# A change to a kernel

A Trainium2 kernel in raw Bass for eight cores. Each change is traced through the code before it is run; then its result is given, and at the end why.

## The inputs

From the reference program:

~~~python
D_MODEL = 2048
BATCH = 8
SEQ = 2048
DEPTH = 1
SSM_WIDTH = D_MODEL // 2
SSM_GROUP = 16
SSM_GROUPS = SSM_WIDTH // SSM_GROUP
SSM_STATE = 64
DT_MIN = 1e-3
DT_MAX = 1e-1
CONV_WIDTH = D_MODEL // 2
CONV_K = 3
D_FF = 5504
EPS = 1e-6
IN_COLS = SSM_WIDTH + 3 * CONV_WIDTH + 2 * D_MODEL
kernel_name = "hybrid_s5_shortconv_macaron_block"
def setup_inputs(seed: int = 0) -> dict:
    key = jax.random.key(seed)
    ks = jax.random.split(key, 32)
    f32 = jnp.float32
    D, F, W, CW, G, N, C = D_MODEL, D_FF, SSM_WIDTH, CONV_WIDTH, SSM_GROUPS, SSM_STATE, SSM_GROUP
    def nrm(k, shape, scale):
        return jax.random.normal(k, shape, f32) * scale
    def gain(k, n):
        return 1.0 + 0.02 * jax.random.normal(k, (n,), f32)
    return {
        "x": jax.random.normal(ks[0], (BATCH, SEQ, D), f32),
        "ffn1_norm": gain(ks[1], D),
        "ffn1_w_gate": nrm(ks[2], (D, F), D ** -0.5),
        "ffn1_w_up": nrm(ks[3], (D, F), D ** -0.5),
        "ffn1_w_down": nrm(ks[4], (F, D), F ** -0.5),
        "mix_norm": gain(ks[5], D),
        "w_in": nrm(ks[6], (D, IN_COLS), D ** -0.5),
        "ssm_lambda_re": -0.5 + 0.01 * jax.random.normal(ks[7], (G, N), f32),
        "ssm_lambda_im": math.pi * jnp.broadcast_to(jnp.arange(N, dtype=f32), (G, N))
                         + 0.01 * jax.random.normal(ks[8], (G, N), f32),
        "ssm_log_dt": jax.random.uniform(ks[9], (G,), f32, math.log(DT_MIN), math.log(DT_MAX)),
        "ssm_b_re": nrm(ks[10], (G, N, C), (2 * C) ** -0.5),
        "ssm_b_im": nrm(ks[11], (G, N, C), (2 * C) ** -0.5),
        "ssm_c_re": nrm(ks[12], (G, C, N), N ** -0.5),
        "ssm_c_im": nrm(ks[13], (G, C, N), N ** -0.5),
        "ssm_d": nrm(ks[14], (W,), 1.0),
        "ssm_w_glu": nrm(ks[15], (W, W), W ** -0.5),
        "ssm_b_glu": nrm(ks[16], (W,), 0.01),
        "ssm_w_out": nrm(ks[17], (W, D), W ** -0.5),
        "conv_w": nrm(ks[18], (CONV_K, CW), CONV_K ** -0.5),
        "conv_b": nrm(ks[19], (CW,), 0.01),
        "conv_w_out": nrm(ks[20], (CW, D), CW ** -0.5),
        "w_o": nrm(ks[21], (D, D), D ** -0.5),
        "ffn2_norm": gain(ks[22], D),
        "ffn2_w_gate": nrm(ks[23], (D, F), D ** -0.5),
        "ffn2_w_up": nrm(ks[24], (D, F), D ** -0.5),
        "ffn2_w_down": nrm(ks[25], (F, D), F ** -0.5),
        "final_norm": gain(ks[26], D),
    }
~~~

## The kernel

This version passes the check below. Parts that the changes do not touch are left out, as marked.

~~~python
import numpy as np
import concourse.bass as bass
import concourse.mybir as mybir
from concourse.bass_utils import run_bass_kernel_spmd
F32 = mybir.dt.float32
BF16 = mybir.dt.bfloat16
AF = mybir.ActivationFunctionType
ALU = mybir.AluOpType
D = 2048
S = 2048
FF = 5504
NF = FF // 128
CH = 1024
NCH = S // CH
NT = CH // 128
L = 8
NM = CH // L
W = 1024
G = 64
TWO_PI = float(2 * np.pi)
MAGIC = 12582912.0
class T:
# ... lines 23 to 33 left out
    def __init__(self, off, size, tiles):
        self.off = off
        self.size = size
        self.tiles = tiles
        self.dead = False
class Prog:
    ENG = ("pe", "act", "dve", "pool", "sp")
    EPOCH = 30000
# ... lines 42 to 49 left out
    def newsem(self, name):
        h = self.nc.alloc_semaphore(name=name)
        self.sems.append(h)
        return len(self.sems) - 1
    def _engev(self, e):
        if self.esem[e] is None or self.ecnt[e] >= self.EPOCH:
            self.esem[e] = self.newsem(f"s_{e}_{len(self.sems)}")
            self.ecnt[e] = 0
        self.ecnt[e] += 1
        return (self.esem[e], self.ecnt[e])
    def _waits(self, eng, reads, writes):
        evs = {}
        for t in reads:
# ... lines 63 to 74 left out
        for s, v in evs.items():
# ... lines 76 to 79 left out
            seen[s] = v
            waits.append((s, v))
        return waits
    def _commit(self, ev, reads, writes):
# ... lines 84 to 87 left out
        for t in reads:
            if t.r.get(s, 0) < v:
                t.r[s] = v
    def op(self, eng, fn, reads=(), writes=()):
        waits = self._waits(eng, reads, writes)
        ev = self._engev(eng)
        self.q[eng].append((waits, fn, (ev[0], 1)))
        self._commit(ev, reads, writes)
        return ev
    def dma(self, eng, fn, reads=(), writes=(), sem_tile=None):
        waits = self._waits(eng, reads, writes)
        st = sem_tile if sem_tile is not None else (writes[0] if writes else reads[0])
        if st.name not in self.dsems:
            self.dsems[st.name] = [self.newsem(f"d_{st.name}"), 0]
        rec = self.dsems[st.name]
        rec[1] += 16
        ev = (rec[0], rec[1])
        self.q[eng].append((waits, fn, (rec[0], 16)))
        self._commit(ev, reads, writes)
        return ev
    def wait_all(self, eng, evs):
        waits = []
        seen = self.seen[eng]
        for s, v in evs:
            if seen.get(s, 0) >= v:
                continue
            seen[s] = v
            waits.append((s, v))
        self.q[eng].append((waits, None, None))
    def emit(self):
        sems = self.sems
        with self.nc.Block() as block:
            def mk(e):
                def body(eng):
                    for waits, fn, inc in self.q[e]:
                        for s, v in waits:
                            eng.wait_ge(sems[s], v)
                        if fn is not None:
                            ins = fn(eng)
# ... lines 127 to 134 left out
C_G1, C_GM, C_G2, C_CW, C_CB, C_SD, C_BG, C_SC2PI = 0, 16, 32, 48, 72, 80, 88, 96
WT = 2048
NB = 16
SWB = 4 * 192 + 4 * 128 + 4 * 256
TBM = NM + 1
def build():
    nc = bass.Bass("TRN2", target_bir_lowering=False)
    P = Prog(nc)
    def din(name, shape, dt=F32):
        return nc.dram_tensor(name, list(shape), dt, kind="ExternalInput").ap()
    def dscr(name, shape, dt):
        return nc.dram_tensor(name, list(shape), dt, kind="Internal").ap()
# ... lines 147 to 163 left out
    iota_d = din("iota", [128, TBM])
    out = nc.dram_tensor("out", [S, D], F32, kind="ExternalOutput").ap()
# ... lines 166 to 171 left out
    x_t = x.rearrange("(c m j) d -> c j m d", c=NCH, j=L)
    out_t = out.rearrange("(c m j) d -> c j m d", c=NCH, j=L)
    Thd = [[T(None, f"hd{i}_{j}") for j in range(4)] for i in range(2 * NT)]
    T_I = [T(None, f"swI{q}") for q in range(8)]
    T_O = [T(None, f"swO{q}") for q in range(8)]
    T_Tp = T(None, "swT")
    T_TAB = [T(None, f"tabd{b}") for b in range(NB)]
# ... lines 179 to 181 left out
    SBB = (nc.sbuf_base + 63) // 64 * 64
    SBE = nc.sbuf_usable_end
    fence = nc.sbuf_tensor("fence", [128, SBE - SBB - 64], mybir.dt.uint8).__enter__()
    handles = {}
    regions = []
    def alloc(name, shape, dt, off, subs=1):
        n = 1
        for s_ in shape[1:]:
            n *= s_
        nbytes = n * (2 if dt == BF16 else 4)
        assert off % 32 == 0 and SBB + off + nbytes <= SBE, (name, off, nbytes)
        key = (name, off, tuple(shape), dt)
        if key not in handles:
            nm = name.rstrip("0123456789_")
            handles[key] = nc.alloc_sbuf_tensor_at(nm, list(shape), dt, offset=SBB + off)
        h = handles[key]
        deps = {}
        keep = []
        for r in regions:
            if r.off < off + nbytes and off < r.off + r.size:
                r.dead = True
                for o in r.tiles:
                    if o.w is not None and deps.get(o.w[0], 0) < o.w[1]:
                        deps[o.w[0]] = o.w[1]
                    for s_, v in o.r.items():
                        if deps.get(s_, 0) < v:
                            deps[s_] = v
                if r.off >= off and r.off + r.size <= off + nbytes:
                    continue
            keep.append(r)
        tiles = [T(h, name if subs == 1 else f"{name}.{i}") for i in range(subs)]
        for t in tiles:
            t.r = dict(deps)
        reg = Region(off, nbytes, tiles)
        for t in tiles:
            t.reg = reg
        keep.append(reg)
        regions[:] = keep
        return tiles[0] if subs == 1 else (h, tiles)
    pb = []
    for i in range(8):
        t = nc.psum_tensor(f"pb{i}", [128, 512], F32).__enter__()
        pb.append(T(t, f"pb{i}"))
    NSLOT = 7
    O_UT = [0, 32768]
    O_RING = 65536
    O_C = O_RING + NSLOT * 4096
    O_VEC, O_IDB, O_CST, O_STAT, O_SM, O_ZC = O_C, O_C + 512, O_C + 768, O_C + 832, O_C + 1088, O_C + 1088 + 7 * 256
    O_A = O_ZC + 64
    assert O_A % 32 == 0
    O_ACT = O_A
    O_SG = O_A + NF * 2048
    O_XQ = O_SG + 4096
    O_HROW = O_XQ + 4096
    O_RES = [O_HROW + 8192 + 2048 * i for i in range(4)] + [O_HROW + 2048 * i for i in range(4)]
    ring = [alloc(f"ring{i}", [128, WT], BF16, O_RING + 4096 * i) for i in range(NSLOT)]
    vec = alloc("vecs", [128, 128], F32, O_VEC)
    identb = alloc("identb", [128, 128], BF16, O_IDB)
    cst = alloc("cst", [128, 4], F32, O_CST)
    stat_h, Tstat = alloc("stat", [128, 64], F32, O_STAT, subs=4)
    sm_h, Tsm = alloc("small", [128, 7, G], F32, O_SM, subs=7)
    I_R, I_INIT, I_LAST, I_COSL, I_SINL, I_T6, I_T7 = range(7)
    zc_h, Tzc = alloc("zcar", [128, 8, 2], F32, O_ZC, subs=8)
    def smv(i):
        return sm_h[:, i, :]
    def col(c):
        return vec.ap[:, c:c + 1]
    class WS:
        def __init__(self):
            self.loads = []
            self.issued = 0
            self.cur = 0
            self.rel = 0
        def add(self, src, n=WT):
            self.loads.append((src, n))
        def pump(self):
            while self.issued < len(self.loads) and self.issued < self.rel + NSLOT:
                src, n = self.loads[self.issued]
                t = ring[self.issued % NSLOT]
                P.dma("pool", lambda e, t=t, src=src, n=n: e.dma_start(out=t.ap[:, 0:n], in_=src, max_dma_last_dim=8192), writes=[t])
                self.issued += 1
        def get(self):
            self.pump()
            t = ring[self.cur % NSLOT]
            assert self.cur < self.issued
            self.cur += 1
            return t
        def done(self, n=1):
            self.rel += n
            self.pump()
    ws = WS()
    DCH = [(k, min(4, NF - k)) for k in range(0, NF, 4)]
# ... lines 274 to 303 left out
    side = []
    def tick(n=1):
        for _ in range(n):
            for g in list(side):
                try:
                    next(g)
                except StopIteration:
                    side.remove(g)
    def drain_side():
        while side:
            tick()
    class Rot:
        def __init__(self, banks):
            self.banks = banks
            self.k = 0
        def next(self):
            b = pb[self.banks[self.k % len(self.banks)]]
            self.k += 1
            return b
    uT = [None, None]
    def new_uT(c):
        uT[c] = alloc(f"uT{c}", [128, 16, CH], BF16, O_UT[c], subs=NT)
    def rstd_ops(k, col0=0):
        st = Tstat[k]
        b = 16 * k
        P.op("act", lambda e: e.activation(out=stat_h[:, b + 1:b + 2], in_=stat_h[:, b:b + 1], func=AF.Sqrt, scale=1.0 / D, bias=cst.ap[:, 0:1]),
             reads=[st, cst], writes=[st])
        P.op("dve", lambda e: e.reciprocal(out=stat_h[:, b + 2:b + 3], in_=stat_h[:, b + 1:b + 2]), reads=[st], writes=[st])
        return stat_h[:, b + 2:b + 3]
    ncnt = [0]
    def hsrc(c, i, src, c0=0, cw=D):
        if src == "x":
            return x_t[c, i][:, c0:c0 + cw], []
        r0 = (c * NT + i) * 128
        return h_d[r0:r0 + 128, c0:c0 + cw], Thd[c * NT + i][c0 // 512:(c0 + cw) // 512]
    def norm_gen(c, src, gcol0, gap=2, first=False):
        new_uT(c)
        uh, ut = uT[c]
        for i in range(NT):
            if first and i % 2:
                hr = alloc("hrowb", [128, D], F32, O_HROW + 8192)
            else:
                hr = alloc("hrow", [128, D], F32, O_HROW)
            ap, rd = hsrc(c, i, src)
            P.dma("sp", lambda e, hr=hr, ap=ap: e.dma_start(out=hr.ap[:], in_=ap), reads=rd, writes=[hr])
            for _ in range(gap):
                yield
            xq = alloc("xqb" if first and i % 2 else "xq", [128, D], BF16, O_SG if first and i % 2 else O_XQ)
            k = ncnt[0] % 4
            ncnt[0] += 1
            st = Tstat[k]
            if first and i % 2 == 0:
                P.op("dve", lambda e, hr=hr, xq=xq, k=k: e.scalar_tensor_tensor(out=xq.ap[:], in0=hr.ap[:], scalar=1.0, in1=hr.ap[:], op0=ALU.mult, op1=ALU.mult,
                                                                               accum_out=stat_h[:, 16 * k:16 * k + 1]),
                     reads=[hr], writes=[xq, st])
            else:
                P.op("act", lambda e, hr=hr, xq=xq, k=k: e.activation(out=xq.ap[:], in_=hr.ap[:], func=AF.Square, accum_out=stat_h[:, 16 * k:16 * k + 1]),
                     reads=[hr], writes=[xq, st])
            rs = rstd_ops(k)
            P.op("act", lambda e, hr=hr, xq=xq, rs=rs: e.activation(out=xq.ap[:], in_=hr.ap[:], func=AF.Copy, scale=rs), reads=[hr, st], writes=[xq])
            for _ in range(gap):
                yield
            for half in range(2):
                bank = pb[6 + half]
                pv = bank.ap[:].bitcast(BF16)
                for q in range(8):
                    kc = half * 8 + q
                    P.op("pe", lambda e, pv=pv, q=q, kc=kc, xq=xq: e.transpose(pv[:, q * 128:(q + 1) * 128], xq.ap[:, kc * 128:(kc + 1) * 128], identb.ap[:]),
                         reads=[xq, identb], writes=[bank])
                g0 = gcol0 + half * 8
                P.op("dve", lambda e, pv=pv, half=half, i=i, g0=g0: e.tensor_tensor(
                        out=uh[:, half * 8:(half + 1) * 8, i * 128:(i + 1) * 128],
                        in0=pv.rearrange("p (k m) -> p k m", k=8),
                        in1=vec.ap[:, g0:g0 + 8].unsqueeze(2).broadcast_to([128, 8, 128]), op=ALU.mult),
                     reads=[bank, vec], writes=[ut[i]])
            if gap:
                yield
    def mm_group(bank, wt, wofs, rhs, n, rd):
        for kc in range(n):
            P.op("pe", lambda e, kc=kc: e.matmul(bank.ap[:], wt.ap[:, wofs + kc * 128:wofs + (kc + 1) * 128], rhs(kc), start=(kc == 0), stop=(kc == n - 1)),
                 reads=[wt] + rd(kc), writes=[bank])
    def u_rhs(c, h):
        uh, ut = uT[c]
        return (lambda kc: uh[:, kc, h * 512:(h + 1) * 512]), (lambda kc: ut[4 * h:4 * h + 4])
    out_evs = []
    def down(c, nf, chunks, lhs, res_src, scale, final=False):
        hfin = []
        if final:
            gf = alloc("gfin", [128, D], F32, O_SG)
            P.dma("sp", lambda e: e.dma_start(out=gf.ap[:], in_=gfin_d), writes=[gf])
            for i in range(NT):
                hfin.append(alloc(f"hfin{i}", [128, D], F32, 8192 * i))
            stf_h, Tstf = alloc("statf", [128, 64], F32, O_STAT, subs=NT)
        for j in range(4):
            res = []
            for i in range(NT):
                t = alloc(f"res{i}", [128, 512], F32, O_RES[i])
                ap, rd = hsrc(c, i, res_src, j * 512, 512)
                P.dma("sp", lambda e, t=t, ap=ap: e.dma_start(out=t.ap[:], in_=ap), reads=rd, writes=[t])
                res.append(t)
            for ck, (f0, n) in enumerate(chunks):
                wt = ws.get()
                for i in range(NT):
                    for q in range(n):
                        f = f0 + q
                        la, lt = lhs(f)
                        P.op("pe", lambda e, i=i, q=q, la=la, f=f, wt=wt: e.matmul(pb[i].ap[:], la[:, i * 128:(i + 1) * 128], wt.ap[:, q * 512:(q + 1) * 512],
                                                                               start=(f == 0), stop=(f == nf - 1)),
                             reads=lt + [wt], writes=[pb[i]])
                    if ck == len(chunks) - 1:
                        t = res[i]
                        if final:
                            hf = hfin[i]
                            dst = hf.ap[:, j * 512:(j + 1) * 512]
                            P.op("dve", lambda e, i=i, t=t, dst=dst: e.scalar_tensor_tensor(out=dst, in0=pb[i].ap[:], scalar=scale, in1=t.ap[:], op0=ALU.mult, op1=ALU.add),
                                 reads=[pb[i], t], writes=[hf])
                            P.op("act", lambda e, dst=dst, t=t, i=i, j=j: e.activation(out=t.ap[:], in_=dst, func=AF.Square, accum_out=stf_h[:, 8 * i + j:8 * i + j + 1]),
                                 reads=[hf], writes=[t, Tstf[i]])
                            if j == 3:
                                b = 8 * i
                                st = Tstf[i]
                                P.op("dve", lambda e, b=b: e.reduce_sum(out=stf_h[:, b + 4:b + 5], in_=stf_h[:, b:b + 4], axis=mybir.AxisListType.X), reads=[st], writes=[st])
                                P.op("act", lambda e, b=b: e.activation(out=stf_h[:, b + 5:b + 6], in_=stf_h[:, b + 4:b + 5], func=AF.Sqrt, scale=1.0 / D, bias=cst.ap[:, 0:1]),
                                     reads=[st, cst], writes=[st])
                                P.op("dve", lambda e, b=b: e.reciprocal(out=stf_h[:, b + 6:b + 7], in_=stf_h[:, b + 5:b + 6]), reads=[st], writes=[st])
                                rs = stf_h[:, b + 6:b + 7]
                                P.op("dve", lambda e, hf=hf, rs=rs: e.scalar_tensor_tensor(out=hf.ap[:], in0=hf.ap[:], scalar=rs, in1=gf.ap[:], op0=ALU.mult, op1=ALU.mult),
                                     reads=[hf, st, gf], writes=[hf])
                                ev = P.dma("sp", lambda e, hf=hf, i=i: e.dma_start(out=out_t[c, i], in_=hf.ap[:]), reads=[hf], sem_tile=hf)
                                out_evs.append(ev)
                        else:
                            P.op("dve", lambda e, i=i, t=t: e.scalar_tensor_tensor(out=t.ap[:], in0=pb[i].ap[:], scalar=scale, in1=t.ap[:], op0=ALU.mult, op1=ALU.add),
                                 reads=[pb[i], t], writes=[t])
                            r0 = (c * NT + i) * 128
                            P.dma("sp", lambda e, t=t, r0=r0, j=j: e.dma_start(out=h_d[r0:r0 + 128, j * 512:(j + 1) * 512], in_=t.ap[:]),
                                  reads=[t], writes=[Thd[c * NT + i][j]], sem_tile=t)
                ws.done()
    def ffn(c, res_src, lead=0, final=False):
        sg = None
        rot = Rot([0, 1, 2, 3])
        act = [None] * NF
        cnt = 0
        seq = [(f, h) for h in range(2) for f in range(lead)] + [(f, h) for f in range(lead, NF) for h in range(2)]
        slots = {}
        left = {}
        for (f, h) in seq:
            if f not in slots:
                slots[f] = (ws.get(), ws.get())
                left[f] = 2
                act[f] = alloc(f"act{f}", [128, CH], BF16, O_ACT + 2048 * f, subs=2)
            rhs, rd = u_rhs(c, h)
            bg, bu = rot.next(), rot.next()
            mm_group(bg, slots[f][0], 0, rhs, 16, rd)
            tick()
            mm_group(bu, slots[f][1], 0, rhs, 16, rd)
            if sg is None and (lead == 0 or f >= lead):
                sg = [alloc(f"sg{i}", [128, 512], F32, O_SG + 2048 * i) for i in range(2)]
            if sg is not None:
                s_ = sg[cnt % 2]
            else:
                s_ = alloc(f"sgx{cnt % 2}", [128, 512], F32, O_ACT + 2048 * (NF - 4 + cnt % 2))
            P.op("act", lambda e, s_=s_, bg=bg: e.activation(out=s_.ap[:], in_=bg.ap[:], func=AF.Silu), reads=[bg], writes=[s_])
            ah, at = act[f]
            P.op("dve", lambda e, s_=s_, bu=bu, ah=ah, h=h: e.tensor_tensor(out=ah[:, h * 512:(h + 1) * 512], in0=bu.ap[:], in1=s_.ap[:], op=ALU.mult),
                 reads=[bu, s_], writes=[at[h]])
            cnt += 1
            left[f] -= 1
            if left[f] == 0:
                ws.done(2)
            tick()
        drain_side()
        down(c, NF, DCH, lambda f: (act[f][0], act[f][1]), res_src, 0.5, final=final)
    def mixer(c):
        o = O_A
        ya_h, Tya = alloc("ya", [128, 8, CH], BF16, o, subs=16)
        yb_h, Tyb = alloc("yb", [128, 8, CH], BF16, o + 16384, subs=16)
        o += 32768
        O_M2 = o
        def bufs(name, shape, dt, n):
            nonlocal o
            sz = 1
            for s_ in shape[1:]:
                sz *= s_
            sz = (sz * (2 if dt == BF16 else 4) + 31) // 32 * 32
# ... lines 488 to 495 left out
        SW = bufs("SW", [128, SWB], BF16, 2)
        TB = bufs("TB", [128, 2, 4, TBM], F32, 2)
        a1 = bufs("a1_", [128, 4, NM], F32, 2)
        a2 = bufs("a2_", [128, 4, NM], F32, 1)
        Z = bufs("Z", [128, 4, TBM], F32, 2)
# ... lines 501 to 528 left out
                        P.dma("sp", lambda e, tb=tb, r0=r0: e.dma_start(out=vb_d[r0:r0 + 128, :], in_=tb.ap[:]), reads=[tb], writes=[T_vb[cb]], sem_tile=tb)
                        P.dma("sp", lambda e, t=t, r0=r0: e.dma_start(out=v_d[r0:r0 + 128, :], in_=t.ap[:]), reads=[t], writes=[T_v[cb]], sem_tile=t)
# ... lines 531 to 611 left out
            P.dma("sp", lambda e: e.dma_start(out=dst, in_=ys.ap[:]), reads=[ys], writes=[T_y[b]], sem_tile=ys)
        def eld(cb):
            r0 = cb * 128
            P.dma("sp", lambda e: e.dma_start(out=v32.ap[:], in_=v_d[r0:r0 + 128, :]), reads=[T_v[cb]], writes=[v32])
            P.dma("sp", lambda e: e.dma_start(out=yre.ap[:], in_=y_d[r0:r0 + 128, :]), reads=[T_y[2 * cb], T_y[2 * cb + 1]], writes=[yre])
# ... lines 617 to 625 left out
        def at(u, fn):
            todo.setdefault(u, []).append(fn)
# ... lines 628 to 654 left out
        def gate(wt, h, q):
            bk = rot2.next()
            rhs, rd = u_rhs(c, h)
            mm_group(bk, wt, 0, rhs, 16, rd)
            t = sab[q][h]
            P.op("act", lambda e: e.activation(out=t.ap[:], in_=bk.ap[:], func=AF.Sigmoid), reads=[bk], writes=[t])
            tick()
# ... lines 662 to 668 left out
        def merge(i, h):
            mh, mt = mg[i]
            sa, sb_ = sab[0][h], sab[1][h]
            P.op("dve", lambda e: e.tensor_tensor(out=mh[:, h * 512:(h + 1) * 512], in0=sa.ap[:], in1=sb_.ap[:], op=ALU.add), reads=[sa, sb_], writes=[mt[h]])
# ... lines 673 to 714 left out
        down(c, 16, [(k, 4) for k in range(0, 16, 4)], lambda f: (mg[f][0], mg[f][1]), "h", 1.0)
    def final_gen(c):
        gf = alloc("gfin", [128, D], F32, O_UT[0])
        P.dma("sp", lambda e: e.dma_start(out=gf.ap[:], in_=gfin_d), writes=[gf])
        for i in range(NT):
# ... lines 720 to 728 left out
            P.op("act", lambda e, hr=hr, xq=xq, k=k: e.activation(out=xq.ap[:], in_=hr.ap[:], func=AF.Square, accum_out=stat_h[:, 16 * k:16 * k + 1]),
                 reads=[hr], writes=[xq, st])
            rs = rstd_ops(k)
            yield
            P.op("dve", lambda e, hr=hr, rs=rs: e.scalar_tensor_tensor(out=hr.ap[:], in0=hr.ap[:], scalar=rs, in1=gf.ap[:], op0=ALU.mult, op1=ALU.mult),
                 reads=[hr, st, gf], writes=[hr])
            ev = P.dma("sp", lambda e, hr=hr, i=i: e.dma_start(out=out_t[c, i], in_=hr.ap[:]), reads=[hr], sem_tile=hr)
            out_evs.append(ev)
            yield
            yield
    def setup_gen():
        O_S = O_UT[1]
        O_H = O_ACT + 26 * 2048
        ho = [O_H]
        def hb(name, shape):
            n = 4
            for s_ in shape[1:]:
                n *= s_
            t = alloc(name, shape, F32, ho[0])
            ho[0] += (n + 31) // 32 * 32
            assert ho[0] <= O_ACT + (NF - 4) * 2048
            return t
        def dve(fn, rd, wr):
            P.op("dve", fn, reads=rd, writes=wr)
        def tt(o, a, b, op, rd, wr):
            P.op("dve", lambda e: e.tensor_tensor(out=o, in0=a, in1=b, op=op), reads=rd, writes=wr)
        def ts(o, a, s1, s2, op0, op1, rd, wr):
            P.op("dve", lambda e: e.tensor_scalar(out=o, in0=a, scalar1=s1, scalar2=s2, op0=op0, op1=op1), reads=rd, writes=wr)
        lam = hb("lam_s", [128, 3, G])
        iota = hb("iota_s", [128, TBM])
        P.dma("sp", lambda e: e.dma_start(out=lam.ap[:], in_=lam_d), writes=[lam])
        P.dma("sp", lambda e: e.dma_start(out=iota.ap[:], in_=iota_d), writes=[iota])
        dve(lambda e: e.memset(smv(I_INIT), 0.0), [], [Tsm[I_INIT]])
        yield
        dt = hb("dt_s", [128, G])
        ld_ = hb("ld_s", [128, G])
        th = hb("th_s", [128, G])
        ph = hb("ph_s", [128, G])
        t0 = hb("t0_s", [128, G])
        t1 = hb("t1_s", [128, G])
        t2 = hb("t2_s", [128, G])
        fre = hb("fre_s", [128, G])
        fim = hb("fim_s", [128, G])
        E9 = hb("E9", [128, 9, G])
        q9 = hb("q9", [128, 2, 9, G])
        P9 = hb("P9", [128, 2, 9, G])
        lre, lim, ldt = lam.ap[:, 0, :], lam.ap[:, 1, :], lam.ap[:, 2, :]
        P.op("act", lambda e: e.activation(out=dt.ap[:], in_=ldt, func=AF.Exp), reads=[lam], writes=[dt])
        ts(lre, lre, -1e-4, None, ALU.min, ALU.bypass, [lam], [lam])
        tt(ld_.ap[:], lre, dt.ap[:], ALU.mult, [lam, dt], [ld_])
        dve(lambda e: e.scalar_tensor_tensor(out=th.ap[:], in0=lim, scalar=1.0 / TWO_PI, in1=dt.ap[:], op0=ALU.mult, op1=ALU.mult), [lam, dt], [th])
        tt(E9.ap[:], ld_.ap[:].unsqueeze(1).broadcast_to([128, 9, G]), iota.ap[:, 0:9].unsqueeze(2).broadcast_to([128, 9, G]), ALU.mult, [ld_, iota], [E9])
        P.op("act", lambda e: e.activation(out=E9.ap[:], in_=E9.ap[:], func=AF.Exp), reads=[E9], writes=[E9])
        P.op("act", lambda e: e.activation(out=smv(I_R), in_=E9.ap[:, 8, :], func=AF.Copy), reads=[E9], writes=[Tsm[I_R]])
        tt(q9.ap[:, 1], th.ap[:].unsqueeze(1).broadcast_to([128, 9, G]), iota.ap[:, 0:9].unsqueeze(2).broadcast_to([128, 9, G]), ALU.mult, [th, iota], [q9])
        ts(q9.ap[:, 0], q9.ap[:, 1], 0.25, None, ALU.add, ALU.bypass, [q9], [q9])
        q9f = q9.ap[:].rearrange("p a b c -> p (a b c)")
# ... lines 786 to 795 left out
        for (dst, add) in ((I_COSL, 0.25), (I_SINL, 0.0)):
# ... lines 797 to 804 left out
        dve(lambda e: e.reciprocal(out=t0.ap[:], in_=t0.ap[:]), [t0], [t0])
        ts(t1.ap[:], are, -1.0, None, ALU.add, ALU.bypass, [P9], [t1])
        tt(fre.ap[:], t1.ap[:], lre, ALU.mult, [t1, lam], [fre])
        tt(t2.ap[:], aim, lim, ALU.mult, [P9, lam], [t2])
        tt(fre.ap[:], fre.ap[:], t2.ap[:], ALU.add, [fre, t2], [fre])
        tt(fre.ap[:], fre.ap[:], t0.ap[:], ALU.mult, [fre, t0], [fre])
        tt(fim.ap[:], aim, lre, ALU.mult, [P9, lam], [fim])
        tt(t2.ap[:], t1.ap[:], lim, ALU.mult, [t1, lam], [t2])
        tt(fim.ap[:], fim.ap[:], t2.ap[:], ALU.subtract, [fim, t2], [fim])
        tt(fim.ap[:], fim.ap[:], t0.ap[:], ALU.mult, [fim, t0], [fim])
        yield
        Q9 = hb("Q9", [128, 4, 9, G])
        fb = [t.ap[:].unsqueeze(1).broadcast_to([128, 9, G]) for t in (fre, fim)]
        tt(Q9.ap[:, 0], P9.ap[:, 0], fb[0], ALU.mult, [P9, fre], [Q9])
        tt(Q9.ap[:, 2], P9.ap[:, 1], fb[1], ALU.mult, [P9, fim], [Q9])
        tt(Q9.ap[:, 0], Q9.ap[:, 0], Q9.ap[:, 2], ALU.subtract, [Q9], [Q9])
        tt(Q9.ap[:, 1], P9.ap[:, 0], fb[1], ALU.mult, [P9, fim], [Q9])
        tt(Q9.ap[:, 2], P9.ap[:, 1], fb[0], ALU.mult, [P9, fre], [Q9])
        tt(Q9.ap[:, 1], Q9.ap[:, 1], Q9.ap[:, 2], ALU.add, [Q9], [Q9])
        ts(Q9.ap[:, 2:4], Q9.ap[:, 0:2], -1.0, None, ALU.mult, ALU.bypass, [Q9], [Q9])
        yield
        lo, hi = slice(0, 64), slice(64, 128)
        so = [O_S]
        def sb_(name, shape, dt_=F32):
            n = 4 if dt_ == F32 else 2
            for s_ in shape[1:]:
                n *= s_
            t = alloc(name, shape, dt_, so[0])
            so[0] += (n + 31) // 32 * 32
            assert so[0] <= O_S + 32768, name
            return t
        def cp(dst, src, rd, wr):
            P.op("dve", lambda e: e.tensor_copy(out=dst, in_=src), reads=rd, writes=wr)
        CK = sb_("CK", [128, G, 16])
# ... lines 839 to 856 left out
        Osb = sb_("Osb", [128, 4, 2, 16, 8], BF16)
        tmp2 = sb_("stmp2", [128, 4, 16, 8])
        for b in range(NB):
            gs = slice(4 * b, 4 * b + 4)
            for v in range(2):
                def cf(k):
                    return coef[k].ap[:, 1:9, gs].rearrange("p e g -> p g e").unsqueeze(2).broadcast_to([128, 4, 16, 8])
                def cc(k):
                    return Ct.ap[:, gs, k, :].unsqueeze(3).broadcast_to([128, 4, 16, 8])
                tt(tmp1.ap[:], cc(0), cf(2 * v), ALU.mult, [Ct, coef[2 * v]], [tmp1])
                tt(tmp2.ap[:], cc(1), cf(2 * v + 1), ALU.mult, [Ct, coef[2 * v + 1]], [tmp2])
                tt(Osb.ap[:, :, v], tmp1.ap[:], tmp2.ap[:], ALU.add, [tmp1, tmp2], [Osb])
            P.dma("sp", lambda e, b=b: e.dma_start(out=SW_d[:, b, 1280:2304], in_=Osb.ap[:].rearrange("p g v c j -> p (g v c j)")),
                  reads=[Osb], writes=[T_O[b // 2]], sem_tile=Osb)
            yield
        so[0] = base1
        Bt = sb_("Bt_s", [128, G, 2, 16])
        idf = sb_("ident_f", [128, 128])
        aP = sb_("aP", [128, 8, G])
        bP = sb_("bP", [128, 8, G])
        P.dma("sp", lambda e: e.dma_start(out=Bt.ap[:], in_=Bt_d), writes=[Bt])
        P.dma("sp", lambda e: e.dma_start(out=idf.ap[:], in_=ident_d), writes=[idf])
        cp(aP.ap[lo], P9.ap[lo, 0, 0:8], [P9], [aP])
        cp(aP.ap[hi], P9.ap[hi, 1, 0:8], [P9], [aP])
        ts(bP.ap[lo], P9.ap[lo, 1, 0:8], -1.0, None, ALU.mult, ALU.bypass, [P9], [bP])
        cp(bP.ap[hi], P9.ap[hi, 0, 0:8], [P9], [bP])
        yield
        yield
        Bp = sb_("Bp", [128, 4, 16, 8])
        bt2 = sb_("bt2", [128, 4, 16, 8])
        Isb = sb_("Isb", [128, 4, 192], BF16)
        for b in range(NB):
            gs = slice(4 * b, 4 * b + 4)
            def pf(t):
                return t.ap[:, ::-1, gs].rearrange("p e g -> p g e").unsqueeze(2).broadcast_to([128, 4, 16, 8])
            def bc(k):
                return Bt.ap[:, gs, k, :].unsqueeze(3).broadcast_to([128, 4, 16, 8])
            tt(Bp.ap[:], bc(0), pf(aP), ALU.mult, [Bt, aP], [Bp])
            tt(bt2.ap[:], bc(1), pf(bP), ALU.mult, [Bt, bP], [bt2])
            tt(Bp.ap[:], Bp.ap[:], bt2.ap[:], ALU.add, [Bp, bt2], [Bp])
            yield
            for g in range(4):
                bg = Bp.ap[:, g].rearrange("p c j -> p (c j)")
                P.op("pe", lambda e, g=g, bg=bg: e.transpose(pb[4].ap[:, g * 128:(g + 1) * 128], bg, idf.ap[:]), reads=[Bp, idf], writes=[pb[4]])
            for g in range(4):
                bg = Bp.ap[:, g].rearrange("p c j -> p (c j)")
                P.op("pe", lambda e, g=g, bg=bg, b=b: e.matmul(pb[5].ap[:, g * 16:(g + 1) * 16], bg, CK.ap[:, 4 * b + g, :], start=True, stop=True), reads=[Bp, CK], writes=[pb[5]])
            pv = pb[4].ap[:].rearrange("p (g s) -> p g s", g=4)
            P.op("act", lambda e, pv=pv: e.activation(out=Isb.ap[:, :, 0:128], in_=pv, func=AF.Copy), reads=[pb[4]], writes=[Isb])
            P.op("act", lambda e, pv=pv: e.activation(out=Isb.ap[:, :, 128:192], in_=pv[:, :, 0:64], func=AF.Copy), reads=[pb[4]], writes=[Isb])
            P.op("act", lambda e, b=b: e.activation(out=Kraw.ap[:, 4 * b:4 * b + 4, :], in_=pb[5].ap[:, 0:64].rearrange("p (g c) -> p g c", g=4), func=AF.Copy), reads=[pb[5]], writes=[Kraw])
            P.dma("sp", lambda e, b=b: e.dma_start(out=SW_d[:, b, 0:768], in_=Isb.ap[:].rearrange("p g s -> p (g s)")),
                  reads=[Isb], writes=[T_I[b // 2]], sem_tile=Isb)
            yield
        so[0] = base1
        shf = sb_("shf", [128, L, 128])
        Tsb = sb_("Tsb", [128, G, 16, 8], BF16)
        shb = sb_("shb", [128, L, 128], BF16)
        P.dma("sp", lambda e: e.dma_start(out=shf.ap[:], in_=shift_d), writes=[shf])
        yield
        cp(shb.ap[:], shf.ap[:], [shf], [shb])
        yield
        for j in range(L):
            for hf in range(2):
                bk = pb[4 + hf]
                gs = slice(32 * hf, 32 * hf + 32)
                P.op("pe", lambda e, j=j, bk=bk, gs=gs: e.matmul(bk.ap[:], shb.ap[:, j, :], Kraw.ap[:, gs, :].rearrange("p g c -> p (g c)"), start=True, stop=True),
                     reads=[shb, Kraw], writes=[bk])
                P.op("act", lambda e, j=j, bk=bk, gs=gs: e.activation(out=Tsb.ap[:, gs, :, j], in_=bk.ap[:].rearrange("p (g c) -> p g c", g=32), func=AF.Copy),
                     reads=[bk], writes=[Tsb])
            yield
        P.dma("sp", lambda e: e.dma_start(out=SW_d[:, :, 768:1280], in_=Tsb.ap[:].rearrange("p (b g) c j -> p b (g c j)", b=NB)), reads=[Tsb], writes=[T_Tp], sem_tile=Tsb)
        so[0] = O_S
        tq = [sb_(f"tq{k}", [128, 2, 4, TBM]) for k in range(2)]
        tr = sb_("tr", [128, 2, 4, TBM])
        trf = tr.ap[:].rearrange("p a g m -> p (a g m)")
        for b in range(NB):
            q_ = tq[b % 2]
            qf = q_.ap[:].rearrange("p a g m -> p (a g m)")
            gs = slice(4 * b, 4 * b + 4)
            tt(q_.ap[:, 1], iota.ap[:].unsqueeze(1).broadcast_to([128, 4, TBM]), ph.ap[:, gs].unsqueeze(2).broadcast_to([128, 4, TBM]), ALU.mult, [iota, ph], [q_])
            ts(q_.ap[:, 0], q_.ap[:, 1], 0.25, None, ALU.add, ALU.bypass, [q_], [q_])
            ts(trf, qf, MAGIC, MAGIC, ALU.add, ALU.subtract, [q_], [tr])
            tt(qf, qf, trf, ALU.subtract, [q_, tr], [q_])
            P.op("act", lambda e, q_=q_: e.activation(out=q_.ap[:, 0], in_=q_.ap[:, 0], func=AF.Sin, scale=TWO_PI), reads=[q_], writes=[q_])
            P.op("act", lambda e, q_=q_: e.activation(out=q_.ap[:, 1], in_=q_.ap[:, 1], func=AF.Sin, scale=col(C_SC2PI)), reads=[q_, vec], writes=[q_])
            P.dma("sp", lambda e, q_=q_, b=b: e.dma_start(out=TAB_d[:, b], in_=q_.ap[:]), reads=[q_], writes=[T_TAB[b]], sem_tile=q_)
            yield
    def seq(*gens):
        for g in gens:
            for _ in g():
                yield
    idf0 = alloc("idf0", [128, 128], F32, O_HROW + 8192 + 7168 - 512)
    P.dma("sp", lambda e: e.dma_start(out=idf0.ap[:], in_=ident_d), writes=[idf0])
    P.dma("sp", lambda e: e.dma_start(out=vec.ap[:], in_=vec_d), writes=[vec])
    P.op("act", lambda e: e.activation(out=identb.ap[:], in_=idf0.ap[:], func=AF.Copy), reads=[idf0], writes=[identb])
    P.op("dve", lambda e: e.memset(cst.ap[:, 0:1], 1e-6), writes=[cst])
    ws.pump()
    for _ in norm_gen(0, "x", C_G1, gap=0, first=True):
        pass
    side.append(seq(lambda: setup_gen(), lambda: norm_gen(1, "x", C_G1)))
    ffn(0, "x", lead=3)
    side.append(norm_gen(0, "h", C_GM))
    ffn(1, "x")
    new_m = norm_gen(1, "h", C_GM)
    side.append(new_m)
    mixer(0)
    side.append(norm_gen(0, "h", C_G2))
    mixer(1)
    side.append(norm_gen(1, "h", C_G2))
    ffn(0, "h")
    side.append(final_gen(0))
    ffn(1, "h", final=True)
# ... lines 970 to 974 left out
    def cols(v, n):
        return np.ascontiguousarray(np.asarray(v, f32).reshape(n, 128).T)
    def tilesA(w, m=128):
        k, n = w.shape
        return np.ascontiguousarray(w.reshape(k // 128, 128, n // m, m).transpose(2, 1, 0, 3).reshape(n // m, 128, (k // 128) * m))
    vec = np.zeros((128, 128), f32)
# ... lines 981 to 1036 left out
        vec=vec, gfin=gfin, lam=lam, Bt=Bt, Ct=Ct, ident=np.eye(128, dtype=f32), perm=perm, shift=shift,
        iota=np.ascontiguousarray(np.broadcast_to(np.arange(TBM, dtype=f32), (128, TBM))),
# ... lines 1039 to 1045 left out
_NC_CACHE = {}
# ... lines 1047 to 1059 left out
def kernel(**inputs):
    return run(inputs, 8).astype(np.float32)
~~~

## The check

Each version is built for the chip and then run in the instruction-level simulator with its race detector on. The run must end, and the outputs must be finite and agree with the reference within bounds. A version can fail by a data race, a semaphore race, a deadlock, NaN or inf, wrong values, a read of memory that it has not written, or a refusal by the build. The simulator fills memory that was never written with NaN and refuses most reads of bytes that still belong to an earlier tile.

## Change 1, to the kernel above

~~~diff
--- before.py
+++ after.py
@@ -229,6 +229,7 @@
     O_VEC, O_IDB, O_CST, O_STAT, O_SM, O_ZC = O_C, O_C + 512, O_C + 768, O_C + 832, O_C + 1088, O_C + 1088 + 7 * 256
     O_A = O_ZC + 64
     assert O_A % 32 == 0
+    O_KEEP = O_A + NF * 2048 + 4096 + 4096 + 16384
     O_ACT = O_A
     O_SG = O_A + NF * 2048
     O_XQ = O_SG + 4096
@@ -336,48 +337,88 @@
             return x_t[c, i][:, c0:c0 + cw], []
         r0 = (c * NT + i) * 128
         return h_d[r0:r0 + 128, c0:c0 + cw], Thd[c * NT + i][c0 // 512:(c0 + cw) // 512]
-    def norm_gen(c, src, gcol0, gap=2, first=False):
+    def sqsum(eng, hr, xq, k):
+        st = Tstat[k]
+        if eng == "dve":
+            P.op("dve", lambda e: e.scalar_tensor_tensor(out=xq.ap[:], in0=hr.ap[:], scalar=1.0, in1=hr.ap[:], op0=ALU.mult, op1=ALU.mult,
+                                                         accum_out=stat_h[:, 16 * k:16 * k + 1]),
+                 reads=[hr], writes=[xq, st])
+        else:
+            P.op("act", lambda e: e.activation(out=xq.ap[:], in_=hr.ap[:], func=AF.Square, accum_out=stat_h[:, 16 * k:16 * k + 1]),
+                 reads=[hr], writes=[xq, st])
+    def scale_rows(hr, xq, k):
+        rs = rstd_ops(k)
+        P.op("act", lambda e: e.activation(out=xq.ap[:], in_=hr.ap[:], func=AF.Copy, scale=rs), reads=[hr, Tstat[k]], writes=[xq])
+    def to_uT(c, i, xq, gcol0, half):
+        uh, ut = uT[c]
+        bank = pb[6 + half]
+        pv = bank.ap[:].bitcast(BF16)
+        for q in range(8):
+            kc = half * 8 + q
+            P.op("pe", lambda e, q=q, kc=kc: e.transpose(pv[:, q * 128:(q + 1) * 128], xq.ap[:, kc * 128:(kc + 1) * 128], identb.ap[:]),
+                 reads=[xq, identb], writes=[bank])
+        g0 = gcol0 + half * 8
+        P.op("dve", lambda e: e.tensor_tensor(out=uh[:, half * 8:(half + 1) * 8, i * 128:(i + 1) * 128],
+                                              in0=pv.rearrange("p (k m) -> p k m", k=8),
+                                              in1=vec.ap[:, g0:g0 + 8].unsqueeze(2).broadcast_to([128, 8, 128]), op=ALU.mult),
+             reads=[bank, vec], writes=[ut[i]])
+    def next_stat():
+        ncnt[0] += 1
+        return (ncnt[0] - 1) % 4
+    def norm_gen(c, src, gcol0, gap=2):
         new_uT(c)
-        uh, ut = uT[c]
         for i in range(NT):
-            if first and i % 2:
-                hr = alloc("hrowb", [128, D], F32, O_HROW + 8192)
-            else:
-                hr = alloc("hrow", [128, D], F32, O_HROW)
+            hr = alloc("hrow", [128, D], F32, O_HROW)
             ap, rd = hsrc(c, i, src)
             P.dma("sp", lambda e, hr=hr, ap=ap: e.dma_start(out=hr.ap[:], in_=ap), reads=rd, writes=[hr])
             for _ in range(gap):
                 yield
-            xq = alloc("xqb" if first and i % 2 else "xq", [128, D], BF16, O_SG if first and i % 2 else O_XQ)
-            k = ncnt[0] % 4
-            ncnt[0] += 1
-            st = Tstat[k]
-            if first and i % 2 == 0:
-                P.op("dve", lambda e, hr=hr, xq=xq, k=k: e.scalar_tensor_tensor(out=xq.ap[:], in0=hr.ap[:], scalar=1.0, in1=hr.ap[:], op0=ALU.mult, op1=ALU.mult,
-                                                                               accum_out=stat_h[:, 16 * k:16 * k + 1]),
-                     reads=[hr], writes=[xq, st])
-            else:
-                P.op("act", lambda e, hr=hr, xq=xq, k=k: e.activation(out=xq.ap[:], in_=hr.ap[:], func=AF.Square, accum_out=stat_h[:, 16 * k:16 * k + 1]),
-                     reads=[hr], writes=[xq, st])
-            rs = rstd_ops(k)
-            P.op("act", lambda e, hr=hr, xq=xq, rs=rs: e.activation(out=xq.ap[:], in_=hr.ap[:], func=AF.Copy, scale=rs), reads=[hr, st], writes=[xq])
+            xq = alloc("xq", [128, D], BF16, O_XQ)
+            k = next_stat()
+            sqsum("act", hr, xq, k)
+            scale_rows(hr, xq, k)
             for _ in range(gap):
                 yield
-            for half in range(2):
-                bank = pb[6 + half]
-                pv = bank.ap[:].bitcast(BF16)
-                for q in range(8):
-                    kc = half * 8 + q
-                    P.op("pe", lambda e, pv=pv, q=q, kc=kc, xq=xq: e.transpose(pv[:, q * 128:(q + 1) * 128], xq.ap[:, kc * 128:(kc + 1) * 128], identb.ap[:]),
-                         reads=[xq, identb], writes=[bank])
-                g0 = gcol0 + half * 8
-                P.op("dve", lambda e, pv=pv, half=half, i=i, g0=g0: e.tensor_tensor(
-                        out=uh[:, half * 8:(half + 1) * 8, i * 128:(i + 1) * 128],
-                        in0=pv.rearrange("p (k m) -> p k m", k=8),
-                        in1=vec.ap[:, g0:g0 + 8].unsqueeze(2).broadcast_to([128, 8, 128]), op=ALU.mult),
-                     reads=[bank, vec], writes=[ut[i]])
-            if gap:
-                yield
+            to_uT(c, i, xq, gcol0, 0)
+            to_uT(c, i, xq, gcol0, 1)
+            yield
+    first_st = {}
+    def first_sq(i):
+        hr = first_st["hx"][i]
+        xq = alloc("xqb" if i % 2 else "xq", [128, D], BF16, O_SG if i % 2 else O_XQ)
+        k = next_stat()
+        sqsum("act" if i % 2 else "dve", hr, xq, k)
+        scale_rows(hr, xq, k)
+        first_st[i] = xq
+    def first_tr(i):
+        to_uT(0, i, first_st[i], C_G1, 0)
+        to_uT(0, i, first_st[i], C_G1, 1)
+    def first_half():
+        new_uT(0)
+        offs = [O_HROW, O_HROW + 8192] + [O_UT[1] + 8192 * q for q in range(4)] + [O_ACT + 8192 * (2 + q) for q in range(2)]
+        first_st["hx"] = [alloc(f"hx{i}", [128, D], F32, offs[i]) for i in range(NT)]
+        for i, hr in enumerate(first_st["hx"]):
+            P.dma("sp", lambda e, hr=hr, i=i: e.dma_start(out=hr.ap[:], in_=x_t[0, i]), writes=[hr])
+        first_sq(0)
+        first_sq(1)
+        for i in range(4):
+            first_tr(i)
+            if i < 2:
+                first_sq(i + 2)
+    def rest_gen():
+        first_sq(4)
+        yield
+        first_sq(5)
+        yield
+        first_tr(4)
+        first_sq(6)
+        yield
+        first_tr(5)
+        first_sq(7)
+        yield
+        first_tr(6)
+        yield
+        first_tr(7)
     def mm_group(bank, wt, wofs, rhs, n, rd):
         for kc in range(n):
             P.op("pe", lambda e, kc=kc: e.matmul(bank.ap[:], wt.ap[:, wofs + kc * 128:wofs + (kc + 1) * 128], rhs(kc), start=(kc == 0), stop=(kc == n - 1)),
@@ -386,7 +427,7 @@
         uh, ut = uT[c]
         return (lambda kc: uh[:, kc, h * 512:(h + 1) * 512]), (lambda kc: ut[4 * h:4 * h + 4])
     out_evs = []
-    def down(c, nf, chunks, lhs, res_src, scale, final=False):
+    def down(c, nf, chunks, lhs, res_src, scale, final=False, extra=None):
         hfin = []
         if final:
             gf = alloc("gfin", [128, D], F32, O_SG)
@@ -402,6 +443,8 @@
                 P.dma("sp", lambda e, t=t, ap=ap: e.dma_start(out=t.ap[:], in_=ap), reads=rd, writes=[t])
                 res.append(t)
             for ck, (f0, n) in enumerate(chunks):
+                if extra is not None and 1 <= ck <= 8:
+                    next(extra, None)
                 wt = ws.get()
                 for i in range(NT):
                     for q in range(n):
@@ -438,7 +481,10 @@
                             P.dma("sp", lambda e, t=t, r0=r0, j=j: e.dma_start(out=h_d[r0:r0 + 128, j * 512:(j + 1) * 512], in_=t.ap[:]),
                                   reads=[t], writes=[Thd[c * NT + i][j]], sem_tile=t)
                 ws.done()
-    def ffn(c, res_src, lead=0, final=False):
+        if extra is not None:
+            for _ in extra:
+                pass
+    def ffn(c, res_src, lead=0, final=False, extra=None):
         sg = None
         rot = Rot([0, 1, 2, 3])
         act = [None] * NF
@@ -472,7 +518,7 @@
                 ws.done(2)
             tick()
         drain_side()
-        down(c, NF, DCH, lambda f: (act[f][0], act[f][1]), res_src, 0.5, final=final)
+        down(c, NF, DCH, lambda f: (act[f][0], act[f][1]), res_src, 0.5, final=final, extra=extra)
     def mixer(c):
         o = O_A
         ya_h, Tya = alloc("ya", [128, 8, CH], BF16, o, subs=16)
@@ -738,15 +784,15 @@
             yield
     def setup_gen():
         O_S = O_UT[1]
-        O_H = O_ACT + 26 * 2048
-        ho = [O_H]
-        def hb(name, shape):
+        ho = [O_HROW, O_ACT + 28 * 2048]
+        hend = [O_KEEP, O_ACT + (NF - 4) * 2048]
+        def hb(name, shape, w=0):
             n = 4
             for s_ in shape[1:]:
                 n *= s_
-            t = alloc(name, shape, F32, ho[0])
-            ho[0] += (n + 31) // 32 * 32
-            assert ho[0] <= O_ACT + (NF - 4) * 2048
+            t = alloc(name, shape, F32, ho[w])
+            ho[w] += (n + 31) // 32 * 32
+            assert ho[w] <= hend[w]
             return t
         def dve(fn, rd, wr):
             P.op("dve", fn, reads=rd, writes=wr)
@@ -755,22 +801,20 @@
         def ts(o, a, s1, s2, op0, op1, rd, wr):
             P.op("dve", lambda e: e.tensor_scalar(out=o, in0=a, scalar1=s1, scalar2=s2, op0=op0, op1=op1), reads=rd, writes=wr)
         lam = hb("lam_s", [128, 3, G])
-        iota = hb("iota_s", [128, TBM])
+        iota, ph = keep["iota"], keep["ph"]
         P.dma("sp", lambda e: e.dma_start(out=lam.ap[:], in_=lam_d), writes=[lam])
-        P.dma("sp", lambda e: e.dma_start(out=iota.ap[:], in_=iota_d), writes=[iota])
         dve(lambda e: e.memset(smv(I_INIT), 0.0), [], [Tsm[I_INIT]])
         yield
         dt = hb("dt_s", [128, G])
         ld_ = hb("ld_s", [128, G])
         th = hb("th_s", [128, G])
-        ph = hb("ph_s", [128, G])
         t0 = hb("t0_s", [128, G])
         t1 = hb("t1_s", [128, G])
         t2 = hb("t2_s", [128, G])
         fre = hb("fre_s", [128, G])
         fim = hb("fim_s", [128, G])
-        E9 = hb("E9", [128, 9, G])
-        q9 = hb("q9", [128, 2, 9, G])
+        E9 = hb("E9", [128, 9, G], 1)
+        q9 = hb("q9", [128, 2, 9, G], 1)
         P9 = hb("P9", [128, 2, 9, G])
         lre, lim, ldt = lam.ap[:, 0, :], lam.ap[:, 1, :], lam.ap[:, 2, :]
         P.op("act", lambda e: e.activation(out=dt.ap[:], in_=ldt, func=AF.Exp), reads=[lam], writes=[dt])
@@ -813,7 +857,7 @@
         tt(fim.ap[:], fim.ap[:], t2.ap[:], ALU.subtract, [fim, t2], [fim])
         tt(fim.ap[:], fim.ap[:], t0.ap[:], ALU.mult, [fim, t0], [fim])
         yield
-        Q9 = hb("Q9", [128, 4, 9, G])
+        Q9 = hb("Q9", [128, 4, 9, G], 1)
         fb = [t.ap[:].unsqueeze(1).broadcast_to([128, 9, G]) for t in (fre, fim)]
         tt(Q9.ap[:, 0], P9.ap[:, 0], fb[0], ALU.mult, [P9, fre], [Q9])
         tt(Q9.ap[:, 2], P9.ap[:, 1], fb[1], ALU.mult, [P9, fim], [Q9])
@@ -865,6 +909,8 @@
                     return Ct.ap[:, gs, k, :].unsqueeze(3).broadcast_to([128, 4, 16, 8])
                 tt(tmp1.ap[:], cc(0), cf(2 * v), ALU.mult, [Ct, coef[2 * v]], [tmp1])
                 tt(tmp2.ap[:], cc(1), cf(2 * v + 1), ALU.mult, [Ct, coef[2 * v + 1]], [tmp2])
+                if v == 0:
+                    yield
                 tt(Osb.ap[:, :, v], tmp1.ap[:], tmp2.ap[:], ALU.add, [tmp1, tmp2], [Osb])
             P.dma("sp", lambda e, b=b: e.dma_start(out=SW_d[:, b, 1280:2304], in_=Osb.ap[:].rearrange("p g v c j -> p (g v c j)")),
                   reads=[Osb], writes=[T_O[b // 2]], sem_tile=Osb)
@@ -882,11 +928,12 @@
         cp(bP.ap[hi], P9.ap[hi, 0, 0:8], [P9], [bP])
         yield
         yield
-        Bp = sb_("Bp", [128, 4, 16, 8])
+        Bps = [sb_(f"Bp{k}", [128, 4, 16, 8]) for k in range(2)]
         bt2 = sb_("bt2", [128, 4, 16, 8])
         Isb = sb_("Isb", [128, 4, 192], BF16)
-        for b in range(NB):
+        def bp_ops(b):
             gs = slice(4 * b, 4 * b + 4)
+            Bp = Bps[b % 2]
             def pf(t):
                 return t.ap[:, ::-1, gs].rearrange("p e g -> p g e").unsqueeze(2).broadcast_to([128, 4, 16, 8])
             def bc(k):
@@ -894,7 +941,8 @@
             tt(Bp.ap[:], bc(0), pf(aP), ALU.mult, [Bt, aP], [Bp])
             tt(bt2.ap[:], bc(1), pf(bP), ALU.mult, [Bt, bP], [bt2])
             tt(Bp.ap[:], Bp.ap[:], bt2.ap[:], ALU.add, [Bp, bt2], [Bp])
-            yield
+        def ik_ops(b):
+            Bp = Bps[b % 2]
             for g in range(4):
                 bg = Bp.ap[:, g].rearrange("p c j -> p (c j)")
                 P.op("pe", lambda e, g=g, bg=bg: e.transpose(pb[4].ap[:, g * 128:(g + 1) * 128], bg, idf.ap[:]), reads=[Bp, idf], writes=[pb[4]])
@@ -907,6 +955,13 @@
             P.op("act", lambda e, b=b: e.activation(out=Kraw.ap[:, 4 * b:4 * b + 4, :], in_=pb[5].ap[:, 0:64].rearrange("p (g c) -> p g c", g=4), func=AF.Copy), reads=[pb[5]], writes=[Kraw])
             P.dma("sp", lambda e, b=b: e.dma_start(out=SW_d[:, b, 0:768], in_=Isb.ap[:].rearrange("p g s -> p (g s)")),
                   reads=[Isb], writes=[T_I[b // 2]], sem_tile=Isb)
+        bp_ops(0)
+        yield
+        for b in range(NB):
+            if b + 1 < NB:
+                bp_ops(b + 1)
+            yield
+            ik_ops(b)
             yield
         so[0] = base1
         shf = sb_("shf", [128, L, 128])
@@ -926,18 +981,25 @@
                      reads=[bk], writes=[Tsb])
             yield
         P.dma("sp", lambda e: e.dma_start(out=SW_d[:, :, 768:1280], in_=Tsb.ap[:].rearrange("p (b g) c j -> p b (g c j)", b=NB)), reads=[Tsb], writes=[T_Tp], sem_tile=Tsb)
-        so[0] = O_S
-        tq = [sb_(f"tq{k}", [128, 2, 4, TBM]) for k in range(2)]
-        tr = sb_("tr", [128, 2, 4, TBM])
+    def setup_tables():
+        iota, ph = keep["iota"], keep["ph"]
+        ot = O_UT[0]
+        tq = []
+        for k in range(2):
+            tq.append(alloc(f"tq{k}", [128, 2, 4, TBM], F32, ot))
+            ot += 4160
+        tr = alloc("tr", [128, 2, 4, TBM], F32, ot)
         trf = tr.ap[:].rearrange("p a g m -> p (a g m)")
         for b in range(NB):
             q_ = tq[b % 2]
             qf = q_.ap[:].rearrange("p a g m -> p (a g m)")
             gs = slice(4 * b, 4 * b + 4)
-            tt(q_.ap[:, 1], iota.ap[:].unsqueeze(1).broadcast_to([128, 4, TBM]), ph.ap[:, gs].unsqueeze(2).broadcast_to([128, 4, TBM]), ALU.mult, [iota, ph], [q_])
-            ts(q_.ap[:, 0], q_.ap[:, 1], 0.25, None, ALU.add, ALU.bypass, [q_], [q_])
-            ts(trf, qf, MAGIC, MAGIC, ALU.add, ALU.subtract, [q_], [tr])
-            tt(qf, qf, trf, ALU.subtract, [q_, tr], [q_])
+            P.op("dve", lambda e, q_=q_, gs=gs: e.tensor_tensor(out=q_.ap[:, 1], in0=iota.ap[:].unsqueeze(1).broadcast_to([128, 4, TBM]),
+                                                               in1=ph.ap[:, gs].unsqueeze(2).broadcast_to([128, 4, TBM]), op=ALU.mult), reads=[iota, ph], writes=[q_])
+            P.op("dve", lambda e, q_=q_: e.tensor_scalar(out=q_.ap[:, 0], in0=q_.ap[:, 1], scalar1=0.25, scalar2=None, op0=ALU.add, op1=ALU.bypass), reads=[q_], writes=[q_])
+            yield
+            P.op("dve", lambda e, qf=qf: e.tensor_scalar(out=trf, in0=qf, scalar1=MAGIC, scalar2=MAGIC, op0=ALU.add, op1=ALU.subtract), reads=[q_], writes=[tr])
+            P.op("dve", lambda e, qf=qf: e.tensor_tensor(out=qf, in0=qf, in1=trf, op=ALU.subtract), reads=[q_, tr], writes=[q_])
             P.op("act", lambda e, q_=q_: e.activation(out=q_.ap[:, 0], in_=q_.ap[:, 0], func=AF.Sin, scale=TWO_PI), reads=[q_], writes=[q_])
             P.op("act", lambda e, q_=q_: e.activation(out=q_.ap[:, 1], in_=q_.ap[:, 1], func=AF.Sin, scale=col(C_SC2PI)), reads=[q_, vec], writes=[q_])
             P.dma("sp", lambda e, q_=q_, b=b: e.dma_start(out=TAB_d[:, b], in_=q_.ap[:]), reads=[q_], writes=[T_TAB[b]], sem_tile=q_)
@@ -946,16 +1008,20 @@
         for g in gens:
             for _ in g():
                 yield
-    idf0 = alloc("idf0", [128, 128], F32, O_HROW + 8192 + 7168 - 512)
+    keep = {}
+    keep["iota"] = alloc("iota_s", [128, TBM], F32, O_KEEP)
+    keep["ph"] = alloc("ph_s", [128, G], F32, O_KEEP + 544)
+    idf0 = alloc("idf0", [128, 128], F32, O_KEEP + 800)
     P.dma("sp", lambda e: e.dma_start(out=idf0.ap[:], in_=ident_d), writes=[idf0])
     P.dma("sp", lambda e: e.dma_start(out=vec.ap[:], in_=vec_d), writes=[vec])
     P.op("act", lambda e: e.activation(out=identb.ap[:], in_=idf0.ap[:], func=AF.Copy), reads=[idf0], writes=[identb])
     P.op("dve", lambda e: e.memset(cst.ap[:, 0:1], 1e-6), writes=[cst])
     ws.pump()
-    for _ in norm_gen(0, "x", C_G1, gap=0, first=True):
-        pass
-    side.append(seq(lambda: setup_gen(), lambda: norm_gen(1, "x", C_G1)))
-    ffn(0, "x", lead=3)
+    first_half()
+    P.dma("sp", lambda e: e.dma_start(out=keep["iota"].ap[:], in_=iota_d), writes=[keep["iota"]])
+    tabs = setup_tables()
+    side.append(seq(rest_gen, setup_gen, lambda: norm_gen(1, "x", C_G1)))
+    ffn(0, "x", lead=3, extra=tabs)
     side.append(norm_gen(0, "h", C_GM))
     ffn(1, "x")
     new_m = norm_gen(1, "h", C_GM)
~~~

### Trace

1. Hunks in order.
 - `O_KEEP` is added just past the residual area.
 - `norm_gen` is split into `sqsum`, `scale_rows`, `to_uT` and `next_stat`. A special start (`first_half`, `rest_gen`) loads chunk 0 into eight `hx` tiles and uses xq, xqb, pb6 and pb7.
 - `down` and `ffn` take `extra`.
 - `hb` gets two areas, O_HROW and O_ACT+28*2048. `iota` and `ph` move to `keep`.
 - The C loop gets one more yield. `Bp` becomes two tiles, and the `bp_ops`/`ik_ops` pair is skewed by one.
 - The table loop becomes `setup_tables`, placed at O_UT[0] and run inside `down` of the first ffn.
 - idf0 moves to O_KEEP+800.

2. Addresses.
 - O_C = 65536+28672 = 94208, and O_A = 94208+2944 = 97152.
 - O_SG = 97152+88064 = 185216, O_XQ = 189312, O_HROW = 193408.
 - O_KEEP = 97152+88064+8192+16384 = 209792, which is O_HROW+16384.
 - iota takes 516 bytes in 544, ph takes 256, and idf0 takes 512, ending at 209792+1312 = 211104. All offsets are multiples of 32.
 - The Trainium skill puts usable SBUF at about 208 KiB (212992 bytes), which leaves 1888 bytes before `sbuf_base` is rounded up. The exact base is not printed. The sum fits unless the base exceeds that, so a small build risk stays.

3. Do the `hx` tiles overlap anything live?
 - hx0 and hx1 fill 193408..209792 and stop exactly at O_KEEP, so idf0, iota and ph are clear.
 - hx2..5 fill O_UT[1] exactly.
 - hx6 and hx7 sit at O_ACT+16384..32768, which are the slots of act8..act15.
 - `new_uT(0)` is 0..32768. xqb is at O_SG and xq at O_XQ. All are disjoint at that time.

4. Order of the xq buffers.
 - `first_half` emits sq0, sq1, tr0, sq2, tr1, sq3, tr2, tr3. `rest_gen` emits sq4, sq5, tr4, sq6, tr5, sq7, tr6, tr7.
 - The even slot goes sq0/tr0, sq2/tr2, sq4/tr4, sq6/tr6, and each transpose precedes the next overwrite. The odd slot is the same.
 - `alloc` copies the old tile's events into `t.r = dict(deps)`, so the new write waits for the old transposes.
 - Stat slots run 0,1,2,3,0,1,2,3, each tracked through `Tstat[k]`. `scale_rows` reads the same k.

5. Is the second half of uT[0] written before its first reader?
 - With lead=3, `seq` is (0,0),(1,0),(2,0),(0,1)... The h=0 groups read `ut[0:4]`, all emitted by `first_half`.
 - Each pass has two `tick()` calls, so six ticks precede (0,1).
 - The ticks emit: 1 sq4; 2 sq5; 3 tr4 and sq6; 4 tr5 and sq7; 5 tr6; 6 tr7, after which the generator falls through into `setup_gen` up to its first yield.
 - The first reader of `ut[4:8]` comes after tick 6, with no tick to spare. An event exists for every tile, so the count closes exactly.

6. Are `hx` tiles overwritten early?
 - act8 is allocated after 4*8 = 32 ticks, while hx7's last use is tick 4. act0..7 do not touch it.
 - `lam` takes O_HROW at tick 6, after hx0 is finished. CK takes O_UT[1] later than sq5.
 - sg takes O_SG first at f=3, past tick 12, while xqb is last read at tick 6.
 - sgx lies in slots 39 and 40, away from everything new.

7. `hb` areas.
 - Area 1 holds E9 2304 + q9 4608 + Q9 9216 = 16128 from 57344, ending at 73472, under 79872.
 - Area 0 holds lam 768, eight tiles of 256 (2048) and P9 4608, 7424 in all of 16384.
 - The old area held 24352 printed bytes of 26624, so hidden `hb` calls can add at most 2272, and 9696 fits.
 - act28 is allocated after 112 ticks. Lines 839 to 856 are left out, but no plausible count there fills a hundred ticks.
 - P9 at O_HROW is read by the aP and bP copies. The next tenant is `hrow` of `norm_gen(1, ...)`, which `seq` starts only after `setup_gen` ends.

8. The `sb_` space with two Bp tiles.
 - From base1: Bt 8192, idf 512, aP and bP 4096, Bps 4096, bt2 2048, Isb 1536, total 20480.
 - The later phase shf 4096 + Tsb 16384 + shb 2048 = 22528 starts at the same base1 and passed the same assert. The new phase is smaller and fits.

9. The Bp skew.
 - bp(0); then b=0: bp(1), yield, ik(0); b=1: bp(2) into Bps[0], after ik(0) was emitted; b=15: no bp, then ik(15) from Bps[1].
 - The PE reads are listed with `reads=[Bp, idf]`, so bp(2) waits for them. pb4 and pb5 are used as before.
 - The extra C-loop yield leaves tmp1 and tmp2 alone, since the only side generator is this `seq`.

10. The tables in `down`.
 - `drain_side()` precedes `down`, so `ph` and everything in setup is already emitted. iota is loaded by the DMA after `first_half`. The line that fills ph is left out, but its name is bound by `iota, ph = keep["iota"], keep["ph"]`.
 - tq0 at 0, tq1 at 4160 and tr at 8320 end at 12448, inside the old uT[0]. All its matmuls are emitted, and `alloc` carries their reads as deps.
 - O_RES ends at 209792, so res loads do not touch iota or ph.
 - DCH has 11 chunks, and ck 1..8 over four j gives 32 `next` calls. Two yields for each of 16 blocks make 32, and the trailing `for _ in extra` drains the rest.
 - The next uT[0] is allocated only after ffn(0) returns. The lambdas bind q_, qf and gs by default arguments; trf is constant.

11. Could `tq` be rewritten under a running DMA? Block b+2 writes the tile that block b's DMA reads. That DMA has `reads=[q_]` and a full +16 event, so the DVE write waits for it. The Trainium skill on DMA says only the full 16 means the data landed, and the counts here rise by 16 per serialized use.

12. Deadlock and PSUM.
 - Every wait refers to an op emitted earlier, so queues cannot form a cycle. That includes table DMAs on sp ahead of res loads.
 - `down` uses all eight banks, and the tables use none. pb6 and pb7 in `rest_gen` are separate from the ffn rotation over 0..3. Same-bank PE and DVE accesses are ordered by tile events, as the skill's PSUM collision rule demands.
 - T_TAB is read by `mixer`, which is traced one ffn call later.

13. Weighing. No fault was met. The riskiest new access is the h=1 read of `ut[4:8]` after exactly six ticks, closed by `first_tr(7)` in the sixth step of `rest_gen`. After it come the 1312 bytes past the old end. The forecast is that the change passes.

Verdict before the run: it passes the check (chance of passing: 88 in 100).

### Result

The version passed the check. It also gave the right result on a Trainium2 chip.

## Why change 1 passed

A near version read memory that it had not written, or went out of bounds:

~~~text
RuntimeError: Attempt to read data for sbuf tensor uT_59 (id: 23) accessed memory that's partially uninitialized
~~~

From that version to this one:

~~~diff
--- before.py
+++ after.py
@@ -407,5 +407,4 @@
                 first_sq(i + 2)
     def rest_gen():
-        yield
         first_sq(4)
         yield
~~~

`ffn` with `lead=3` emits three h=0 pairs, two `tick()` calls each, so six ticks come before the first h=1 matmul, which reads `ut[4:8]`. `rest_gen` needs exactly six resumptions: sq4; sq5; tr4 and sq6; tr5 and sq7; tr6; tr7. The sixth emits `first_tr(7)`, whose DVE writes become events on `ut[7]`, so the matmul waits for them. There is no tick to spare.

The near version starts `rest_gen` with one more `yield`. Its first tick emits nothing, and after six ticks only `first_tr(6)` is out. The matmul of f=0, h=1 then reads columns 512 to 1023 while the last 128 columns, those of i=7, have no writer yet. `_waits` cannot wait for an op not yet emitted. The message names tensor `uT_59` and "partially uninitialized" memory, which fits; it does not name the instruction, so that matmul is the likely reader.

The deciding rule comes from the code: dependencies are recorded in emission order, so a writer must be emitted before its reader. The message shows the refusal. Before the change, the whole of `norm_gen(0, ...)` was emitted in `for _ in norm_gen(0, "x", C_G1, gap=0, first=True)` ahead of `ffn`, and that order protected the read.

The trace in hindsight. The forecast was right. Step 5 decided it: six ticks against six resumptions, "with no tick to spare"; the near version's run shows that one more yield breaks it. Step 2 left `sbuf_base` open; the build settles that the 211104 bytes fit. Step 7 rested on hidden `hb` calls and yields ("no plausible count" is a guess), and step 10 on the hidden write of `ph`; the passing run found no fault there, and the correct chip result agrees.

To carry over. When work that was emitted before a loop becomes a generator advanced by ticks inside it, count the resumptions up to the last write against the ticks emitted before the first read of those bytes, since a dependency tracker working in emission order cannot wait for a later write.
